# A change to a kernel

A Trainium2 kernel in raw Bass. Each change is traced through the code before it is run; then its result is given, and at the end why.

## The inputs

From the reference program:

~~~python
D_MODEL = 1024
BATCH = 1
SEQ = 256
DEPTH = 2
GRID_W = 64
CTX_LEN = 256
A_WIDTH = D_MODEL // 4
A_GROUPS = 4
A_GDIM = A_WIDTH // A_GROUPS
CHUNK = 128
B_HEAD_DIM = 64
B_HEADS = (D_MODEL // 2) // B_HEAD_DIM
B_KV_HEADS = B_HEADS // 4
B_WIDTH = B_HEADS * B_HEAD_DIM
WINDOW = 128
BLOCK = 128
C_V_DIM = 64
C_QK_DIM = C_V_DIM // 2
C_HEADS = (D_MODEL // 4) // C_V_DIM
C_WIDTH = C_HEADS * C_V_DIM
Q_BLOCK = 128
MIX_WIDTH = A_WIDTH + B_WIDTH + C_WIDTH
PROJ_SIZES = (2 * A_WIDTH, B_WIDTH, B_KV_HEADS * B_HEAD_DIM, B_KV_HEADS * B_HEAD_DIM,
              C_HEADS * 2 * C_QK_DIM, C_HEADS * 2 * C_QK_DIM, C_WIDTH)
PROJ_WIDTH = sum(PROJ_SIZES)
D_FF = 256 * ((8 * D_MODEL // 3 + 255) // 256)
CONV_W = 3
ROPE_BASE = 10000.0
EPS = 1e-6
N_MIXERS = 2
N_HEADS = 8
KV_HEADS = 2
GROUP = N_HEADS // KV_HEADS
HEAD_DIM = D_MODEL // N_HEADS
Q_DIM = N_HEADS * HEAD_DIM
KV_DIM = KV_HEADS * HEAD_DIM
AXIS_DIM = HEAD_DIM // 2
AXIS_PAIRS = AXIS_DIM // 2
D_FF_2 = 2816
def setup_inputs(seed=0):
    out = dict(first_inputs(seed))
    for name, value in second_inputs(seed + 1).items():
        if name != "x":
            out[name + "_2"] = value
    return out
def setup_inputs(seed=0):
    import zlib
    import numpy as np
    out = dict(_drawn_inputs(seed))
    spreads = {}
    factors = {'b_ada': 3.798,
     'norm1_g': 8.0,
     'norm2_g': 8.0,
     'a_bs': 8.0,
     'b_qnorm': 8.0,
     'b_knorm': 8.0,
     'b_sink': 8.0,
     'c_qnorm': 8.0,
     'c_knorm': 8.0,
     'c_lam': 8.0,
     'c_subln': 56.928,
     'conv_b': 8.0,
     'g_pre_mix_2': 3.428,
     'g_post_mix_2': 21.528,
     'g_post_ffn_2': 23.712,
     'g_q_2': 21.843,
     'g_k_2': 23.475,
     'b_pool_2': 64.0,
     'pool_scale_2': 29.264,
     'conv_b_2': 28.447,
     'b_mod_2': 3.312,
     'g_pre_ffn_2': 7.162}
    for name, (base, spread) in spreads.items():
        noise = np.random.default_rng([zlib.crc32(name.encode()), seed]).standard_normal(out[name].shape)
        drawn = base * np.exp(spread * noise) if base else spread * noise
        out[name] = __import__('jax').numpy.asarray(drawn.astype(out[name].dtype))
    for name, factor in factors.items():
        out[name] = (out[name] * factor).astype(out[name].dtype)
    return out
~~~

## The kernel

This version passes the check below. Parts that the changes do not touch are left out, as marked.

~~~python
import math
from contextlib import ExitStack
import numpy as np
import concourse.bass as bass
from concourse import mybir
F32, F32R, BF16 = mybir.dt.float32, mybir.dt.float32r, mybir.dt.bfloat16
ALU = mybir.AluOpType
ACT = mybir.ActivationFunctionType
AX = mybir.AxisListType
P = 128
D = 1024
KT = D // P
# ... lines 13 to 16 left out
NLAYER = 4
IS_L = [True, True, False, False]
TN = [512, 512, 512, 256]
TT = [512, 256, 256, 256]
LAM_INIT = [0.8 - 0.6 * math.exp(-0.3 * i) for i in range(2)]
NEG = -float(2 ** 100)
NPROJ = [16, 16, 12, 4]
# ... lines 24 to 27 left out
LAYER_BLOCKS = [NPROJ[l] + NOUT[l] + NUP + NDOWN for l in range(NLAYER)]
BASE = [sum(LAYER_BLOCKS[:l]) for l in range(NLAYER + 1)]
# ... lines 30 to 32 left out
TPROJ = [17, 16, 12, 8]
LAYER_TILES = [TPROJ[l] + NOUT[l] + NUP + KT for l in range(NLAYER)]
TBASE = [sum(LAYER_TILES[:l]) for l in range(NLAYER + 1)]
# ... lines 36 to 40 left out
L_QK = ["ck0", "ck1", "cq0", "cq1", "bk", "bq0", "bq1", "bq2", "bq3"]
S_PROJ = ["k0", "k1"] + [f"q{h}" for h in range(8)] + ["v0", "v1"]
S_QK = ["k0", "k1"] + [f"q{h}" for h in range(8)]
# ... lines 44 to 81 left out
def qk_kind(l, name):
    if IS_L[l]:
        kind = name[0]
# ... lines 85 to 87 left out
def stat_cols(l):
# ... lines 89 to 91 left out
    for n in names:
        kind, nh, nt, _ = qk_kind(l, n)
# ... lines 94 to 98 left out
def build(nc, A):
    ctx = ExitStack()
    with ctx:
# ... lines 102 to 125 left out
        NT = sb("NT", [P, 2, 512], at=yat + 4096)
# ... lines 127 to 164 left out
        VV = sb("VV", [P, 4, 384], at=w0 + 51200)
        AU = sb("AU", [P, 2, 512], at=w0 + 57344)
        AV = sb("AV", [P, 4, 256], at=w0 + 61440)
        OT = sb("OT", [P, 4, 768], at=w0 + 65536)
        TAB = sb("TAB", [P, 1536], at=w0 + 77824)
        WST = sb("WST", [P, 4, P], at=w0 + 83968)
        BS = sb("BS", [P, 2, P], at=w0 + 86016)
# ... lines 172 to 183 left out
        banks = [ctx.enter_context(nc.psum_tensor(f"B{i}", [P, 512], F32)) for i in range(8)]
        GB, MODP, STAT, RB = banks[4], banks[5], banks[6], banks[7]
        def sem(name):
            return ctx.enter_context(nc.semaphore(name))
# ... lines 188 to 190 left out
        hi_done, lo_done, blk_used, drained = sem("hi_done"), sem("lo_done"), sem("blk_used"), sem("drained")
# ... lines 192 to 204 left out
        qsq, qstat, qrs, qrr, qre, qrb, qnorm, qrot, qrope, chain = (
            sem("qsq"), sem("qstat"), sem("qrs"), sem("qrr"), sem("qre"), sem("qrb"), sem("qnorm"), sem("qrot"),
            sem("qrope"), sem("chain"))
        vn_ready, amix, amul, a_hi, bfc = sem("vn_ready"), sem("amix"), sem("amul"), sem("a_hi"), sem("bfc")
        qc_hi, qc_lo, av_rs = sem("qc_hi"), sem("qc_lo"), sem("av_rs")
        stacked = [sem(f"stacked{q}") for q in range(4)]
        sc_mm, nm_done, p_done, pd_done, pt_mm, pt_ev, pv_mm = (sem("sc_mm"), sem("nm_done"), sem("p_done"),
                                                                sem("pd_done"), sem("pt_mm"), sem("pt_ev"),
                                                                sem("pv_mm"))
# ... lines 214 to 255 left out
        qk_names = [L_QK, L_QK, S_QK]
        def items(l):
            out, grp = [], 0
            for qt in range(TT[l] // P):
                for h in range(8):
                    val = lambda kt, h=h: SV[:, kt, P * (h // 4):P * (h // 4) + P]
                    out.append(dict(h=h, qt=qt, keys=(0, 512), q=2 + h, k=h // 4, val=val, grp=grp, n=len(out),
                                    last=h % 4 == 3, first=h % 4 == 0))
# ... lines 264 to 268 left out
        def slots(l):
            out, nq = [], TT[l] // P
            for j in range(8 * nq):
                qt, h, kind = j // 8, j % 8 // 2, "cb"[j % 2]
                S = dict(j=j, kind=kind, qt=qt, h=h, keys=(0, 512) if qt < 2 else (256, 512), u=2 * j, first=h == 0,
                         last=h == 3, grp=2 * qt + (kind == "b"), n=[3 * (j // 2)])
# ... lines 275 to 289 left out
        OB = {"c": banks[6], "b": banks[7]}
# ... lines 291 to 296 left out
        def proj_tiles(l):
            names, out, b = proj_names[l], [], 0
            while b < len(names):
# ... lines 300 to 307 left out
                for q in range(0, nq, per):
                    out.append(dict(b=b, name=name, blocks=blocks, qs=list(range(q, q + per)), last=q + per == nq))
                b += blocks
            assert len(out) == TPROJ[l]
            return out
# ... lines 313 to 318 stand in the diff
            return [q if 0 <= q < nqk else None for q in (slot - 1, slot - (3 if IS_L[l] else 2))]
        def mixes(l):
            nq = TT[l] // P
            return ([("b", qt, banks[(0, 1, 4)[qt] if qt < nq - 1 else 5]) for qt in range(nq)]
                    + [("c", h, banks[6 + h]) for h in range(nq // 2)])
        STEPS = [None, None, {4 * j + 8: [j] for j in range(4)}]
        MIXES = [mixes(0), mixes(1)]
        NMIX = [len(MIXES[0]), len(MIXES[1]), 4]
        assert mt_base == [0, NMIX[0], NMIX[0] + NMIX[1]]
        def mix_out(l, j, T):
            kind, k, bank = MIXES[l][j]
# ... lines 330 to 332 left out
        OUT_BANKS = [[2, 3, 0, 1], [2, 3, 0, 1], [0, 1, 2, 3]]
# ... lines 334 to 404 left out
        def _(gp):
# ... lines 406 to 416 left out
            def tables(l):
                if l:
                    gp.wait_ge(blk_used, BASE[l])
# ... lines 420 to 440 left out
            def proj(l):
                for i in range(NSLOT[l]):
# ... lines 443 to 446 left out
                    root, _ = lagged(l, i)
# ... lines 448 to 500 left out
        def _(act):
            act_f = nc.scalar.activation
            def hi_split(n4, s, kts):
                act.wait_ge(raw_ready[s], 16 * n4 + 16)
                if not (isinstance(n4, int) and n4 == 0):
                    act.wait_ge(blk_used, 4 * n4 - 3 + s)
                act_f(WH[s][:, 0:kts, :], RAW[s][:, 0:kts, :], ACT.Copy).then_inc(hi_done, 1)
            def ahead(n):
                if n + 4 < BASE[NLAYER]:
                    hi_split((n + 4) // 4, (n + 4) % 4, block_kts(n + 4))
            def row_out(g):
# ... lines 512 to 519 left out
                act_f(ROW[:], GB[:], ACT.Copy).then_inc(gb_ev, 1)
            def first_squares(kt):
# ... lines 522 to 525 left out
                act_f(SQ[:, kt % 2, :] if kt else ACC[:], X[:, kt, :], ACT.Square).then_inc(acc_sq, 1)
            def late_squares(key, c):
                l, which = key
                r = ROUND[key]
                if which[0] == "p":
                    act.wait_ge(drained, TBASE[l] + 2 * c + 2)
# ... lines 532 to 536 left out
                act_f(SQ[:, c % 2, :].rearrange("p (a b) -> p a b", b=256), src, ACT.Square).then_inc(sq_ready, 2)
            def roots(key):
# ... lines 539 to 544 left out
                act_f(RS[:, 0:nt], STAT[:, 0:nt], ACT.Sqrt, scale=1.0 / D, bias=epsc).then_inc(rs_ready, 1)
# ... lines 546 to 575 left out
            def warm(func):
                act_f(WARM[:, warmed[0]:warmed[0] + 1], epsc, func)
                warmed[0] += 1
            def tile_squares(l, which, m, a, bank):
# ... lines 580 to 582 left out
                first = isinstance(m, int) and m == 0
# ... lines 584 to 586 left out
                if not IS_L[l]:
                    act_f(out, bank[:, 0:t], ACT.Square).then_inc(acc_sq, 1)
                    return
                act.wait_ge(drained, (TOUT0[l] if which == "out" else TDOWN0[l]) + m + 1)
                if isinstance(m, int):
                    act_f(out, X[:, m, 0:t], ACT.Square).then_inc(acc_sq, 1)
                else:
                    act_f(SQ[:, a:a + 1, 0:t], X[:, bass.ds(m, 1), 0:t], ACT.Square).then_inc(acc_sq, 1)
            warmed = [0]
            def proj(l):
# ... lines 597 to 599 left out
                for i in range(NSLOT[l]):
                    q = i - QS[l]
                    if IS_L[l] and 0 <= q - 4 < 4:
                        k, t = q - 4, proj_tokens(l, L_QK[q - 4])
                        act.wait_ge(qnorm, nq + k + 1)
                        for h in range(2 * (k % 2), 2 * (k % 2) + 2):
                            act_f((SCKH if k < 2 else SCQ)[:, h, 0:t], QC[k][:, 0:t], ACT.Copy).then_inc(qc_hi, 1)
                    if IS_L[l] and q == 2:
# ... lines 608 to 616 stand in the diff
                        else:
                            part += 1
                            act.wait_ge(tile_mm, part)
                        if name in qk_names[l]:
                            if nq + q >= 2:
                                act.wait_ge(qstat, nq + q - 1)
                            act_f(SQ[:, q % 2, 0:t], bank[:, 0:t], ACT.Square).then_inc(qsq, 1)
                            act_f(qk_tile(l, q)[:, 0:t], bank[:, 0:t], ACT.Copy, scale=vec(l, qk_kind(l, name)[3])
                                  ).then_inc(drained, 1)
                        elif name[:2] == "au":
                            act_f(AU[:, int(name[2]), 0:t], bank[:, 0:t], ACT.Gelu_apprx_tanh).then_inc(drained, 1)
                        else:
                            to = {"bv": VV, "av0": AV, "v0": SV}[name]
                            nqs, w = len(T["qs"]), P * T["blocks"]
                            act_f(to[:, T["qs"][0]:T["qs"][0] + nqs, :],
                                  bank[:, 0:nqs * w].rearrange("p (a b) -> p a b", b=w),
                                  ACT.Gelu_apprx_tanh if name == "av0" else ACT.Copy).then_inc(drained, 1)
                    root, _ = lagged(l, i)
                    if root is not None:
                        name = qk_names[l][root]
                        kind, nh, nt, _ = qk_kind(l, name)
                        c, w = col[name], nh * nt
# ... lines 639 to 645 stand in the diff
                        row_out({(0, 7): 1, (0, 15): 2, (1, 5): 5, (2, 8): 7}[l, i])
                    if IS_L[l] and i == 5:
                        act.wait_ge(tab_in[l], 48)
                        for k in range(3):
                            src = ident if k == 0 else TAB[:, LT[f"mask{k - 1}"]:LT[f"mask{k - 1}"] + P]
                            ins = act_f(BFC[:, k, :], src, ACT.Copy)
                        ins.then_inc(bfc, 1)
            def copy_pt(l, i, nk):
# ... lines 654 to 656 left out
                act_f(PTS[:, i % 2, 0:nk], banks[2 + i % 2][:, 0:nk], ACT.Copy).then_inc(pt_ev, 1)
            def weave(l):
                S, nq = SLOTS[l], TT[l] // P
                ub, ib = total(NUNIT, l), total(NITEM, l)
                def exps(s):
# ... lines 662 to 670 left out
                    if s["kind"] == "b" and s["last"]:
                        g = s["qt"]
                        act.wait_ge(sink_in, g + 1 + (4 if l else 0))
                        act_f(SM[:, 8 * g:8 * g + 8], SM[:, 8 * g:8 * g + 8], ACT.Exp).then_inc(sink_exp, 1)
                def gated_hi(b):
                    act.wait_ge(amul, 2 * l + b + 1)
                    act_f(HH[:, b, 0:TT[l]], AU[:, b, 0:TT[l]], ACT.Copy).then_inc(a_hi, 1)
# ... lines 678 to 681 left out
                def mix_hi(j):
                    out, src = mix_out(l, j, HH)
                    act.wait_ge(mt_mm, mt_base[l] + j + 1)
                    if MIXES[l][j][0] == "c":
                        ins = act_f(out, src, ACT.Copy, scale=LAM[:, l, 3:4])
                    else:
                        ins = act_f(out, src, ACT.Copy)
                    ins.then_inc(m_hi, 1)
                for j in range(len(S) + 2):
                    if j >= 2:
                        s = S[j - 2]
                        for i in s["n"]:
# ... lines 694 to 701 stand in the diff
                for j in range(nq - 1, NMIX[l]):
                    mix_hi(j)
            def attention(l):
                its = ITEMS[l]
                ub, ib = total(NUNIT, l), total(NITEM, l)
                def exps(it):
# ... lines 708 to 711 left out
                    act_f(PB[:, u % 4, :], SBANK[u % 3][:], ACT.Exp, bias=SM[:, 320 + u:321 + u], scale=-1.0,
                          accum_out=SM[:, 384 + u:385 + u]).then_inc(p_done, 1)
                def mix_hi(j):
                    qt, c, n, m = mix_groups(l)[j]
                    act.wait_ge(mt_mm, mt_base[l] + j + 1)
                    act_f(HH[:, m:m + n, P * qt:P * qt + P], banks[5][:].rearrange("p (a b) -> p a b", b=P),
                          ACT.Copy).then_inc(m_hi, 1)
                for j in range(len(its) + 8):
                    if 2 <= j < len(its) + 2:
# ... lines 721 to 726 stand in the diff
                for m in range(NOUT[l]):
                    n = OUT0[l] + m
                    bank = banks[OUT_BANKS[l][m % 4]]
                    if m == 6:
                        warm(ACT.Sqrt)
                    if not IS_L[l]:
                        act.wait_ge(blk_used, n + 1)
                        tile_squares(l, "out", m, m % 2, bank)
                        act_f(YB[:, m, :], bank[:, 0:256], ACT.Copy, scale=DER[:, 2, m, 0:1]).then_inc(drained, 1)
# ... lines 736 to 739 left out
            def w_up(l):
                t = TT[l]
                def body(i, last):
                    for j in range(2):
# ... lines 744 to 752 left out
                        act.wait_ge(blk_used, 4 * n4 + s0 + 1)
                        act_f(yg, banks[s0][:, 0:t], ACT.Identity, scale=g_w(1), bias=cbg).then_inc(affine, 1)
                        split(n4, s0, last)
                        act.wait_ge(drained, TUP0[l] + 4 * i + s0 + 1)
                        act_f(yg, yg, ACT.Silu).then_inc(silu_done, 1)
                        act.wait_ge(blk_used, 4 * n4 + s0 + 2)
                        if IS_L[l]:
# ... lines 760 to 763 left out
                            act_f(yv, banks[s0 + 1][:, 0:t], ACT.Identity, scale=v_w, bias=cbv).then_inc(affine, 1)
# ... lines 765 to 767 left out
                        else:
                            act.wait_ge(drained, TUP0[l] + 4 * i + s0 + 2)
                        mid = MIDH[t][:, pair, :] if isinstance(i, int) else MIDH[t][:, bass.ds(pair, 1), :]
                        act_f(mid, yv if isinstance(i, int) else Y[:, 2 * j + 1:2 * j + 2, 0:t], ACT.Copy).then_inc(
# ... lines 772 to 776 left out
            def w_down(l):
                def body(i, last):
                    if last:
                        warm(ACT.Sqrt)
                    for a in range(2):
                        for s in range(4):
                            n4 = DOWN0[l] // 4 + 2 * i + a
                            act.wait_ge(blk_used, 4 * n4 + s + 1)
                            if s == 3 and not IS_L[l]:
# ... lines 786 to 792 left out
                                act_f(yb, src, ACT.Copy, scale=gate).then_inc(drained, 1)
# ... lines 794 to 805 left out
            act_f(CV[:, 0:4 * KT], CV[:, 0:4 * KT], ACT.Silu).then_inc(cv_ready, 1)
            for l in range(2):
                act.wait_ge(lam_dots, l + 1)
                act_f(LAM[:, l, 0:2], LAM[:, l, 0:2], ACT.Exp).then_inc(lam_exp, 1)
# ... lines 810 to 814 left out
            for l in range(NLAYER):
# ... lines 816 to 823 left out
                else:
                    act.wait_ge(gw_used, unit_index(10, 3) + 1)
                    for g in range(4):
                        act.wait_ge(pooled, g + 1)
                        act_f(HH[:, 2 * g:2 * g + 2, 0:256], HG[:, 2 * g:2 * g + 2, :], ACT.Copy).then_inc(pool_hi, 1)
# ... lines 829 to 840 left out
        def _(dve):
            v = nc.vector
            links = [0]
            def link(ins):
                ins.then_inc(chain, 1)
                links[0] += 1
                dve.wait_ge(chain, links[0])
# ... lines 848 to 851 left out
            def ahead(n):
                if n + 4 < BASE[NLAYER]:
                    lo_split((n + 4) // 4, (n + 4) % 4, block_kts(n + 4))
            def mod_apply(g, second):
# ... lines 856 to 859 left out
                v.tensor_tensor(m, m, t, ALU.add).then_inc(mod_add, 1)
# ... lines 861 to 876 left out
            def norm(key):
# ... lines 878 to 886 left out
                if which[0] == "p":
# ... lines 888 to 901 left out
                    def add_back(c):
                        dve.wait_ge(post_t, base // 2 + c + 1)
                        x = X[:, 2 * c:2 * c + 2, 0:256]
                        v.tensor_tensor(x, x, NORM[256][:, 2 * (c % 2):2 * (c % 2) + 2, :], ALU.add).then_inc(resid, 2)
# ... lines 906 to 942 left out
            def proj(l):
# ... lines 944 to 946 left out
                def v_squares():
                    n = TT[l] // P
                    dve.wait_ge(drained, TBASE[l] + QS[l])
                    v.tensor_tensor(AVS[:, 0:n, :], AV[:, 0:n, :], AV[:, 0:n, :], ALU.mult).then_inc(av_sq, 1)
                    dve.wait_ge(av_sq, 2 * l + 1)
                    v.tensor_reduce(SM[:, 240:240 + 4 * n], AVS[:, 0:n, :].rearrange("p a (g c) -> p (a g) c", c=64),
                                    AX.X, ALU.add).then_inc(av_sq, 1)
                def v_means():
                    n = TT[l] // P
                    dve.wait_ge(av_rs, l + 1)
                    link(v.reciprocal(SM[:, 224:224 + 4 * n], SM[:, 104:104 + 4 * n]))
# ... lines 958 to 963 stand in the diff
                    dve.wait_ge(qrot, nq + q + 1)
                    x = qk_tile(l, q)[:, 0:256]
                    v.tensor_tensor(NT[:, q % 2, 0:256], banks[3][:, 0:256], TAB[:, tab[ss]:tab[ss] + 256], ALU.mult)
                    link(v.tensor_tensor(x, x, TAB[:, tab[cc]:tab[cc] + 256], ALU.mult))
                    v.tensor_tensor(x, x, NT[:, q % 2, 0:256], ALU.add).then_inc(qrope, 1)
                for i in range(NSLOT[l]):
                    root, norm_q = lagged(l, i)
                    k = i - QS[l] - 4
# ... lines 972 to 978 left out
                    if norm_q is not None:
                        nt = qk_kind(l, names[norm_q])[2]
                        dve.wait_ge(qrb, nq + norm_q + 1)
                        dve.wait_ge(qrope, nq + norm_q + 1)
                        x = qk_tile(l, norm_q)[:, 0:nt * P]
                        v.tensor_tensor(x, x, RB[:, 0:nt * P], ALU.mult).then_inc(qnorm, 1)
                    if root is not None:
                        if root == 0:
                            dve.wait_ge(tab_in[l], 48 if IS_L[l] else 16)
                        rope(root)
                    if root is not None:
                        _, nh, nt, _ = qk_kind(l, names[root])
                        c = col[names[root]]
                        dve.wait_ge(qrs, nq + root + 1)
# ... lines 993 to 999 stand in the diff
                        mod_apply({(0, 10): 1, (1, 4): 4, (1, 9): 5, (2, 11): 7}[l, i], l // 2)
            def weave(l):
                S, nq = SLOTS[l], TT[l] // P
                ub, ib, gbs = total(NUNIT, l), total(NITEM, l), total(NGROUP, l)
                def minima(s):
# ... lines 1005 to 1013 left out
                    if s["kind"] == "b":
# ... lines 1015 to 1017 left out
                        if s["last"]:
                            dve.wait_ge(nm_done, ub + s["u"] + 2)
                            g = s["qt"]
                            v.tensor_tensor(SM[:, 8 * g:8 * g + 8], SM[:, 314 + at:322 + at], vec(l, "sink", 0, 8),
                                            ALU.add).then_inc(sink_in, 1)
                def combine(s):
# ... lines 1024 to 1030 left out
                    v.scalar_tensor_tensor(out=PB[:, u % 4, 0:nk], in0=PB[:, (u + 1) % 4, 0:nk],
                                           scalar=SM[:, 465 + at:466 + at], in1=PB[:, u % 4, 0:nk], op0=ALU.mult,
                                           op1=ALU.add).then_inc(pd_done, 1)
                def group(s):
                    qt, bank = s["qt"], OB[s["kind"]]
                    dve.wait_ge(pv_mm, ib + s["n"][-1] + 1)
                    if s["kind"] == "b":
# ... lines 1038 to 1042 left out
                        v.tensor_tensor(OT[:, qt, 0:512].rearrange("p (h c) -> p h c", c=64),
                                        bank[:, 0:512].rearrange("p (h c) -> p h c", c=64),
                                        SM[:, 64 + 8 * k:72 + 8 * k].unsqueeze(2).broadcast_to((P, 8, 64)),
                                        ALU.mult).then_inc(group_out, 1)
                        return
                    u0 = s["at"] - 6
                    v.tensor_tensor(OT[:, qt, 512:768].rearrange("p (h c) -> p h c", c=64),
                                    bank[:, 0:256].rearrange("p (h c) -> p h c", c=64),
                                    SM[:, 464 + u0:472 + u0:2].unsqueeze(2).broadcast_to((P, 4, 64)),
                                    ALU.mult).then_inc(group_out, 1)
# ... lines 1053 to 1055 left out
                    link(v.tensor_tensor(NT[:, 0, 0:256], OT[:, qt, 512:768], OT[:, qt, 512:768], ALU.mult))
                    v.tensor_reduce(SM[:, 528 + 4 * qt:532 + 4 * qt],
                                    NT[:, 0, 0:256].rearrange("p (h c) -> p h c", c=64), AX.X,
                                    ALU.add).then_inc(c_sq, 1)
                def means():
                    dve.wait_ge(c_rs, l + 1)
                    link(v.reciprocal(SM[:, 560:560 + 4 * nq], SM[:, 544:544 + 4 * nq]))
                    for h in range(nq // 2):
                        o = OT[:, 2 * h:2 * h + 2, 512:768].rearrange("p a (h c) -> p a h c", c=64)
# ... lines 1065 to 1077 stand in the diff
                                    ALU.subtract).then_inc(a_lo, 1)
                def mix_lo(j):
                    out, src = mix_out(l, j, HL)
                    hi = mix_out(l, j, HH)[0].bitcast(F32)
                    dve.wait_ge(m_hi, mt_base[l] + j + 1)
                    if MIXES[l][j][0] == "c":
                        ins = v.scalar_tensor_tensor(out=out, in0=src, scalar=LAM[:, l, 3:4], in1=hi, op0=ALU.mult,
# ... lines 1085 to 1090 left out
                for j in range(len(S) + 4):
                    if j >= 4 and S[j - 4]["last"]:
                        group(S[j - 4])
                    if j < len(S):
# ... lines 1095 to 1104 stand in the diff
                        for k in range(nq - 1):
                            mix_lo(k)
                means()
                for k in range(nq - 1, NMIX[l]):
                    mix_lo(k)
            def attention(l):
# ... lines 1111 to 1116 left out
                def group(it):
# ... lines 1118 to 1121 left out
                    v.tensor_tensor(SOT[:, qt, c:c + 512].rearrange("p (h c) -> p h c", c=P),
                                    OBANK[g % 2][:, 0:512].rearrange("p (h c) -> p h c", c=P),
                                    SM[:, 464 + u0:468 + u0].unsqueeze(2).broadcast_to((P, 4, P)),
                                    ALU.mult).then_inc(group_out, 1)
                def mix_lo(j):
                    qt, c, n, m = mix_groups(l)[j]
                    dve.wait_ge(m_hi, mt_base[l] + j + 1)
                    v.tensor_tensor(HL[:, m:m + n, P * qt:P * qt + P], banks[5][:].rearrange("p (a b) -> p a b", b=P),
                                    HH[:, m:m + n, P * qt:P * qt + P].bitcast(F32), ALU.subtract).then_inc(m_lo, 1)
                for j in range(len(its) + 8):
                    if j < len(its):
                        minima(its[j])
                    if 4 <= j < len(its) + 4 and its[j - 4]["last"]:
# ... lines 1135 to 1140 stand in the diff
                for s in range(segs[TT[l]]):
                    cols = slice(256 * s, 256 * s + 256)
                    if isinstance(m, int):
                        x, g, y = X[:, m, cols], mod(l, part, m, s), bank[:, cols]
                    else:
                        x = X[:, bass.ds(m, 1), cols]
                        g = MOD[:, bass.ds(48 * l + 8 * part + m, 1), s:s + 1].rearrange("p a b -> p (a b)")
                        y = bank[:, cols].unsqueeze(1)
                    ins = v.scalar_tensor_tensor(out=x, in0=y, scalar=g, in1=x, op0=ALU.mult, op1=ALU.add)
                ins.then_inc(drained, 1)
            def accumulate(l, which, m, a):
# ... lines 1152 to 1155 left out
                v.tensor_tensor(ACC[:, 0:t], ACC[:, 0:t], SQ[:, a, 0:t], ALU.add).then_inc(acc_done, 1)
            def w_out(l):
                for m in range(NOUT[l]):
                    if IS_L[l]:
                        dve.wait_ge(blk_used, OUT0[l] + m + 1)
# ... lines 1161 to 1167 left out
            def w_up(l):
# ... lines 1169 to 1172 left out
                def body(i, last):
                    for j in range(2):
# ... lines 1175 to 1182 left out
                        def taps(which):
# ... lines 1184 to 1186 left out
                            v.scalar_tensor_tensor(out=y[:, :, 1:256], in0=b[:, :, 0:255], scalar=w(0, which),
                                                   in1=y[:, :, 1:256], op0=ALU.mult, op1=ALU.add).then_inc(tap0, 1)
                            dve.wait_ge(tap0, affine_base(l) + per * pair + which + 1)
                            v.scalar_tensor_tensor(out=y[:, :, 0:255], in0=b[:, :, 1:256], scalar=w(2, which),
                                                   in1=y[:, :, 0:255], op0=ALU.mult, op1=ALU.add).then_inc(drained, 1)
# ... lines 1192 to 1194 left out
                        if IS_L[l]:
                            taps(1)
                            dve.wait_ge(silu_done, pg + 1)
                            dve.wait_ge(drained, TUP0[l] + 4 * i + s0 + 2)
                            v.tensor_tensor(yv, yv, yg, ALU.mult).then_inc(prod, 1)
                        else:
                            dve.wait_ge(silu_done, pg + 1)
                            dve.wait_ge(blk_used, 4 * n4 + s0 + 2)
                            v.tensor_tensor(yv, banks[s0 + 1][:, 0:t], yg, ALU.mult).then_inc(drained, 1)
# ... lines 1204 to 1213 left out
            def weigh(n):
# ... lines 1215 to 1218 left out
                if n % 16 < 2:
                    v.tensor_scalar(acc, WINV[n % 6][:], c, None, ALU.mult).then_inc(weighed_v, 1)
                else:
                    dve.wait_ge(weighed_v, n - 1)
                    v.scalar_tensor_tensor(out=acc, in0=WINV[n % 6][:], scalar=c, in1=acc, op0=ALU.mult,
                                           op1=ALU.add).then_inc(weighed_v, 1)
            def w_down(l):
                def body(i, last):
                    for a in range(2):
                        for s in range(4):
                            n4 = DOWN0[l] // 4 + 2 * i + a
                            if s == 3 and IS_L[l]:
                                dve.wait_ge(blk_used, 4 * n4 + s + 1)
# ... lines 1232 to 1331 left out
        def _(pe):
            mm = nc.tensor.matmul
# ... lines 1334 to 1344 left out
            def products_tok(s, blocks, bank, qs):
                w = P * blocks
                for j, q in enumerate(qs):
                    cols = slice(P * q, P * q + P)
                    out = bank[:, w * j:w * j + w].rearrange("p (a b) -> p a b", b=P)
                    for k in range(8):
                        wh, wl = WHI[:, s:s + blocks, k, :], WLO[:, s:s + blocks, k, :]
                        mm(out, HH[:, k, cols], wh, start=k == 0, stop=False)
                        mm(out, HH[:, k, cols], wl, start=False, stop=False)
                        ins = mm(out, HL[:, k, cols], wh, start=False, stop=k == 7)
                return ins
# ... lines 1356 to 1420 left out
            def proj(l):
# ... lines 1422 to 1425 left out
                def sums(q):
                    kind, nh, nt, _ = qk_kind(l, names[q])
                    pe.wait_ge(qsq, nq + q + 1)
                    if nq + q:
                        pe.wait_ge(qrs, nq + q)
# ... lines 1431 to 1442 left out
                def rotate(q):
                    kind = qk_kind(l, names[q])[0]
                    c = {"b": LT["perm64"], "c": LT["perm32"], "s": ST["perm128"]}[kind]
                    pe.wait_ge(drained, TBASE[l] + QS[l] + q + 1)
                    if q:
# ... lines 1448 to 1458 stand in the diff
                            ins = products(n % 4, 8, bank, proj_tokens(l, T["name"]),
                                           ready=(nl_ready, base) if i == 0 else None)
                        else:
                            ins = products_tok(n % 4, T["blocks"], bank, T["qs"])
                        if T["last"]:
                            ins.then_inc(blk_used, T["blocks"])
                        else:
                            ins.then_inc(tile_mm, 1)
                    root, spr = lagged(l, i)
                    if root is not None:
                        sums(root)
                        if root == 0:
                            pe.wait_ge(tab_in[l], 48 if IS_L[l] else 16)
                        rotate(root)
                    if (l, i) in ((0, 9), (1, 3), (1, 8), (2, 10)):
                        mod_turn({(0, 9): 1, (1, 3): 4, (1, 8): 5, (2, 10): 7}[l, i])
                    if l == 0 and i < 16:
                        mod_unit(1 + i // 8, i % 8)
                    if l == 2 and i in (2, 4, 7):
# ... lines 1478 to 1483 stand in the diff
                if i >= 2:
                    pe.wait_ge(pt_ev, total(NITEM, l) + i - 1)
                for k in range(nk // P):
                    ins = nc.tensor.transpose(banks[2 + i % 2][:, P * k:P * k + P], PB[:, u % 4, P * k:P * k + P], ident)
                ins.then_inc(pt_mm, 1)
            def weave(l):
                S, nq = SLOTS[l], TT[l] // P
                ub, ib, gbs = total(NUNIT, l), total(NITEM, l), total(NGROUP, l)
                qb = total([9, 9, 10], l)
                def scores(s):
# ... lines 1494 to 1505 left out
                    for k, u in enumerate(us):
                        ins = mm(SB[u % 4][:, 0:b - a], QKB[64 * k:64 * k + 64, 1 + h, P * qt:P * qt + P],
# ... lines 1508 to 1510 left out
                    if qt < 2:
                        c = P * (1 - qt)
                        for u in us:
# ... lines 1514 to 1519 stand in the diff
                        else:
                            pe.wait_ge(p_done, ub + s["u"] + k + 1)
                        turn(l, i, s["u"] + k, s["keys"][1] - s["keys"][0])
                def values(s):
# ... lines 1524 to 1544 stand in the diff
                        pe.wait_ge(group_out, gbs + 2 * k + 2)
                        pe.wait_ge(p_done, ub + (len(S) - 1 if bank in (banks[0], banks[1]) else len(S)) * 2)
                        for a in range(4):
                            ins = nc.tensor.transpose(bank[:, P * a:P * a + P], OT[:, k, P * a:P * a + P], ident)
                    else:
                        pe.wait_ge(group_out, gbs + 2 * nq)
                        pe.wait_ge(ot_ready, total([2, 1], l) + k + 1)
                        for q in range(2):
                            for a in range(2):
                                c = 512 + P * a
# ... lines 1555 to 1572 stand in the diff
                        values(S[j - 3])
                    if 2 <= j < len(S) + 2:
                        turns(S[j - 2])
                    if j >= len(S) and j - len(S) < nq - 1:
# ... lines 1577 to 1590 left out
            def attention(l):
# ... lines 1592 to 1594 left out
                pe.wait_ge(drained, TBASE[l] + TPROJ[l])
                pe.wait_ge(qnorm, nq + len(qk_names[l]))
# ... lines 1597 to 1640 left out
            def w_out(l):
# ... lines 1642 to 1646 left out
                for m in range(8):
                    n = OUT0[l] + m
                    pe.wait_ge(lo_done, n + 1)
                    if m >= 4:
                        pe.wait_ge(drained, TOUT0[l] + m - 3)
                    products(n % 4, 8, banks[OUT_BANKS[l][m % 4]], TT[l], first=m >= len(begun),
                             ks=begun[m] if m < len(begun) else None).then_inc(blk_used, 1)
# ... lines 1654 to 1658 left out
            def w_up(l):
                t = TT[l]
                def body(i, last):
                    n4 = UP0[l] // 4 + i
                    for s in range(4):
                        pe.wait_ge(lo_done, 4 * n4 + s + 1)
                        pe.wait_ge(drained, TUP0[l] + 4 * i + s - 3)
                        products(s, 8, banks[s], t, ready=(nl_ready, nbase) if s == 0 else None).then_inc(blk_used, 1)
# ... lines 1667 to 1840 left out
~~~

## The check

Each version is built for the chip and then run in the instruction-level simulator with its race detector on. The run must end, and the outputs must be finite and agree with the reference within bounds. A version can fail by a data race, a semaphore race, a deadlock, NaN or inf, wrong values, a read of memory that it has not written, or a refusal by the build. The simulator fills memory that was never written with NaN and refuses most reads of bytes that still belong to an earlier tile.

## Change 1, to the kernel above

~~~diff
--- before.py
+++ after.py
@@ -313,6 +313,11 @@
         TILES = [proj_tiles(l) for l in range(3)]
         QS = [next(i for i, T in enumerate(TILES[l]) if T["name"] == qk_names[l][0]) for l in range(3)]
         NSLOT = [max(TPROJ[l], QS[l] + len(qk_names[l]) + 3) for l in range(3)]
+        def tile_bank(l, i):
+            if IS_L[l] and i >= TPROJ[l] - 2:
+                return banks[3 if i == TPROJ[l] - 2 else 2]
+            return banks[i % 3]
+        LATE_SPLITS = [{2 + 2 * b: BASE[l] + NPROJ[l] - n + b for b in range(n)} for l, n in enumerate((3, 3, 2))]
         PART0 = [sum(not T["last"] for m in range(l) for T in TILES[m]) for l in range(3)]
         def lagged(l, slot):
             nqk, slot = len(qk_names[l]), slot - QS[l]
@@ -608,9 +613,9 @@
                         act.wait_ge(av_sq, 2 * l + 2)
                         act_f(SM[:, 104:104 + TT[l] // 32], SM[:, 240:240 + TT[l] // 32], ACT.Sqrt, scale=1.0 / 64,
                               bias=epsc).then_inc(av_rs, 1)
-                    if i < TPROJ[l]:
+                    if i < TPROJ[l] - IS_L[l]:
                         T = TILES[l][i]
-                        name, n, bank = T["name"], BASE[l] + T["b"], banks[i % 3]
+                        name, n, bank = T["name"], BASE[l] + T["b"], tile_bank(l, i)
                         t = proj_tokens(l, name)
                         if T["last"]:
                             act.wait_ge(blk_used, n + T["blocks"])
@@ -639,7 +644,9 @@
                         act.wait_ge(qstat, nq + root + 1)
                         act_f(SM[:, c:c + w], STAT[:, c:c + w], ACT.Sqrt, scale=1.0 / {"b": 64, "c": 32, "s": P}[kind],
                               bias=epsc).then_inc(qrs, 1)
-                    if i < TPROJ[l] and TILES[l][i]["last"]:
+                        if root == len(qk_names[l]) - 1:
+                            warm(ACT.Exp)
+                    if i < TPROJ[l] - 1 and TILES[l][i]["last"]:
                         for b in range(TILES[l][i]["blocks"]):
                             ahead(BASE[l] + TILES[l][i]["b"] + b)
                     if (l, i) in ((0, 7), (0, 15), (1, 5), (2, 8)):
@@ -694,8 +701,13 @@
                             copy_pt(l, i, s["keys"][1] - s["keys"][0])
                     if j < len(S):
                         exps(S[j])
-                    if j in (3, 4):
-                        gated_hi(j - 3)
+                    if j == 1:
+                        act.wait_ge(blk_used, BASE[l] + NPROJ[l])
+                        act_f(VV[:, TN[l] // P - 1, :], tile_bank(l, TPROJ[l] - 1)[:, 0:384], ACT.Copy).then_inc(drained, 1)
+                    if j in LATE_SPLITS[l]:
+                        ahead(LATE_SPLITS[l][j])
+                    if j in (7, 8):
+                        gated_hi(j - 7)
                 for j in range(nq - 1):
                     mix_hi(j)
                 mean_roots()
@@ -721,6 +733,8 @@
                         copy_pt(l, its[j - 2]["n"], 512)
                     if j < len(its):
                         exps(its[j])
+                    if j in LATE_SPLITS[l]:
+                        ahead(LATE_SPLITS[l][j])
                     for k in STEPS[l].get(j - 1, []):
                         mix_hi(k)
             def w_out(l):
@@ -958,6 +972,14 @@
                     o = AV[:, 0:n, :].rearrange("p a (g c) -> p (a g) c", c=64)
                     v.tensor_tensor(o, o, SM[:, 224:224 + 4 * n].unsqueeze(2).broadcast_to((P, 4 * n, 64)),
                                     ALU.mult).then_inc(vn_ready, 1)
+                def gated(b):
+                    t = TT[l]
+                    dve.wait_ge(amix, 2 * l + b + 1)
+                    dve.wait_ge(qrope, nq + 9)
+                    link(v.tensor_tensor(NT[:, b, 0:t].rearrange("p (a c) -> p a c", c=P),
+                                         STAT[:, 0:t].rearrange("p (a c) -> p a c", c=P),
+                                         BS[:, b, :].unsqueeze(1).broadcast_to((P, t // P, P)), ALU.add))
+                    v.tensor_tensor(AU[:, b, 0:t], AU[:, b, 0:t], NT[:, b, 0:t], ALU.mult).then_inc(amul, 1)
                 def rope(q):
                     kind = qk_kind(l, names[q])[0]
                     tab, cc, ss = {"b": (LT, "c64", "s64"), "c": (LT, "c32", "s32"), "s": (ST, "c128", "s128")}[kind]
@@ -993,7 +1015,9 @@
                         v.reciprocal(SM[:, 120 + c:120 + c + nh * nt], SM[:, c:c + nh * nt]).then_inc(qrr, 1)
                     if IS_L[l] and i - QS[l] in (1, 3):
                         v_squares() if i - QS[l] == 1 else v_means()
-                    if i < TPROJ[l] and TILES[l][i]["last"]:
+                    if IS_L[l] and i - QS[l] in (10, 11):
+                        gated(i - QS[l] - 10)
+                    if i < TPROJ[l] - 1 and TILES[l][i]["last"]:
                         for b in range(TILES[l][i]["blocks"]):
                             ahead(BASE[l] + TILES[l][i]["b"] + b)
                     if (l, i) in ((0, 10), (1, 4), (1, 9), (2, 11)):
@@ -1065,13 +1089,6 @@
                         r = SM[:, 560 + 8 * h:568 + 8 * h].rearrange("p (a h) -> p a h", a=2)
                         v.tensor_tensor(o, o, r.unsqueeze(3).broadcast_to((P, 2, 4, 64)), ALU.mult).then_inc(
                             ot_ready, 1)
-                def gated(b):
-                    t = TT[l]
-                    dve.wait_ge(amix, 2 * l + b + 1)
-                    link(v.tensor_tensor(NT[:, b, 0:t].rearrange("p (a c) -> p a c", c=P),
-                                         banks[6 + b][:, 0:t].rearrange("p (a c) -> p a c", c=P),
-                                         BS[:, b, :].unsqueeze(1).broadcast_to((P, t // P, P)), ALU.add))
-                    v.tensor_tensor(AU[:, b, 0:t], AU[:, b, 0:t], NT[:, b, 0:t], ALU.mult).then_inc(amul, 1)
                 def gated_lo(b):
                     dve.wait_ge(a_hi, 2 * l + b + 1)
                     v.tensor_tensor(HL[:, b, 0:TT[l]], AU[:, b, 0:TT[l]], HH[:, b, 0:TT[l]].bitcast(F32),
@@ -1095,10 +1112,10 @@
                         minima(S[j])
                     if 1 <= j <= len(S) and S[j - 1]["kind"] == "c":
                         combine(S[j - 1])
-                    if j in (1, 2):
-                        gated(j - 1)
-                    if j in (4, 5):
-                        gated_lo(j - 4)
+                    if j - 1 in LATE_SPLITS[l]:
+                        ahead(LATE_SPLITS[l][j - 1])
+                    if j in (8, 9):
+                        gated_lo(j - 8)
                     if j == 6:
                         derive(l, 1)
                     if j == len(S) + 2:
@@ -1135,6 +1152,8 @@
                         group(its[j - 4])
                     if j == 6:
                         derive(l, 2)
+                    if j - 1 in LATE_SPLITS[l]:
+                        ahead(LATE_SPLITS[l][j - 1])
                     for k in STEPS[l].get(j - 1, []):
                         mix_lo(k)
             def residual(l, part, m, bank):
@@ -1448,11 +1467,25 @@
                         pe.wait_ge(qrope, nq + q)
                     mm(banks[3][:, 0:256], TAB[:, c:c + P], qk_tile(l, q)[:, 0:256], start=True,
                        stop=True).then_inc(qrot, 1)
+                def gated_mix(b):
+                    if b:
+                        pe.wait_ge(amul, 2 * l + 1)
+                    else:
+                        pe.wait_ge(vn_ready, l + 1)
+                        pe.wait_ge(qrs, nq + 9)
+                    for t in range(TT[l] // P):
+                        for e in range(2):
+                            g = 2 * b + e
+                            ins = mm(STAT[64 * e:64 * e + 64, P * t:P * t + P], AV[:, t, 64 * g:64 * g + 64],
+                                     WST[:, g, :], start=True, stop=True)
+                    ins.then_inc(amix, 1)
                 for i in range(NSLOT[l]):
-                    if i < TPROJ[l]:
+                    if i < TPROJ[l] - IS_L[l]:
                         T = TILES[l][i]
-                        n, bank = BASE[l] + T["b"], banks[i % 3]
+                        n, bank = BASE[l] + T["b"], tile_bank(l, i)
                         pe.wait_ge(lo_done, n + T["blocks"])
+                        if IS_L[l] and i == TPROJ[l] - 2:
+                            pe.wait_ge(qrope, nq + 9)
                         if i >= 3:
                             pe.wait_ge(drained, TBASE[l] + i - 2)
                         if T["qs"] is None:
@@ -1478,6 +1511,8 @@
                         mod_unit(7, {2: 5, 4: 6, 7: 7}[i])
                     if spr is not None:
                         spread(spr)
+                    if IS_L[l] and i - QS[l] in (10, 11):
+                        gated_mix(i - QS[l] - 10)
                 if l == 0:
                     mod_turn(2)
             def turn(l, i, u, nk):
@@ -1514,6 +1549,8 @@
                             mm(SB[u % 4][:, c:c + P], BFC[:, 0, :], BFC[:, 1 + qt, :], start=False,
                                stop=True).then_inc(sc_mm, 1)
                 def turns(s):
+                    if s["j"] == 0:
+                        pe.wait_ge(drained, TBASE[l] + TPROJ[l])
                     for k, i in enumerate(s["n"]):
                         if s["kind"] == "c":
                             pe.wait_ge(pd_done, total([16, 8], l) + s["j"] // 2 + 1)
@@ -1524,21 +1561,18 @@
                     a, b = s["keys"]
                     if s["first"] and s["qt"]:
                         pe.wait_ge(group_out, gbs + s["grp"] - 1)
-                    elif s["first"]:
-                        pe.wait_ge(amul, 2 * l + 1 + (s["kind"] == "b"))
+                    elif s["first"] and s["kind"] == "c":
+                        pe.wait_ge(amul, 2 * l + 2)
                     for c, vals, i in zip(s["cols"], s["vals"], s["n"]):
                         pe.wait_ge(pt_ev, ib + i + 1)
                         for k in range((b - a) // P):
                             ins = mm(OB[s["kind"]][:, c:c + 64], PTS[:, i % 2, P * k:P * k + P], vals[a // P + k],
                                      start=k == 0, stop=k == (b - a) // P - 1)
                         ins.then_inc(pv_mm, 1)
-                def gated_mix(b):
-                    for t in range(nq):
-                        for e in range(2):
-                            g = 2 * b + e
-                            ins = mm(banks[6 + b][64 * e:64 * e + 64, P * t:P * t + P], AV[:, t, 64 * g:64 * g + 64],
-                                     WST[:, g, :], start=True, stop=True)
-                    ins.then_inc(amix, 1)
+                def last_tile():
+                    T = TILES[l][-1]
+                    pe.wait_ge(drained, TBASE[l] + TPROJ[l] - 2)
+                    products_tok((BASE[l] + T["b"]) % 4, 3, tile_bank(l, TPROJ[l] - 1), T["qs"]).then_inc(blk_used, 3)
                 def mix(j):
                     kind, k, bank = MIXES[l][j]
                     if kind == "b":
@@ -1555,18 +1589,16 @@
                                 ins = nc.tensor.transpose(bank[:, 256 * a + P * q:256 * a + P * q + P],
                                                           OT[:, 2 * k + q, c:c + P], ident)
                     ins.then_inc(mt_mm, 1)
-                pe.wait_ge(vn_ready, l + 1)
-                pe.wait_ge(qrs, qb + 9)
-                gated_mix(0)
-                pe.wait_ge(drained, TBASE[l] + TPROJ[l])
+                pe.wait_ge(drained, TBASE[l] + 14)
                 for q in range(4):
                     pe.wait_ge(stacked[q], (128 if q < 2 else 64) * (l + 1))
                 for j in range(len(S) + 3):
                     if j == 1:
                         pe.wait_ge(qnorm, qb + 9)
-                        gated_mix(1)
                         pe.wait_ge(bfc, l + 1)
                         pe.wait_ge(mod_add, (3, 6)[l])
+                    if j == 2:
+                        last_tile()
                     if j < len(S):
                         scores(S[j])
                     if j >= 3:
~~~

### Trace

**Step 1. Inventory, in diff order.**
- `tile_bank` is added: for `IS_L` layers, tile TPROJ-2 goes to bank 3 and tile TPROJ-1 to bank 2. `LATE_SPLITS` is added.
- ACT proj stops before the last L tile and takes its bank from `tile_bank`.
- ACT gains `warm(ACT.Exp)` after the last root, and `ahead` skips the last tile.
- ACT weave: j==1 drains the last tile into `VV[:, 3, :]`. Late `ahead` calls are added, and `gated_hi` moves from j 3,4 to 7,8.
- ACT attention gains late `ahead`.
- DVE proj gains `gated`, reading STAT (bank 6) instead of banks 6 and 7, called at i-QS 10,11. Its `ahead` skips the last tile.
- DVE weave loses `gated`, moves `gated_lo` to 8,9 and gains late `ahead`. DVE attention gains late `ahead`.
- PE proj gains `gated_mix` into STAT, the `tile_bank` choice and a `qrope` wait.
- PE weave: `turns` gains a `drained` wait, `values` changes its `amul` wait, `last_tile` is added at j==2, and the opening waits change.

**Step 2. Tile layout.** L blocks are nine q/k blocks, au0, au1, av0 (2) and bv (3), which makes 16. At 384 columns bv takes one token tile per bank, so 4 tiles. Layer 0 has 9+2+2+4 = 17 and layer 1 has 9+2+1+4 = 16, both matching TPROJ. The name order is left out. `last_tile` passes 3 blocks and the drain is 384 wide, so bv is last. `v_squares` waits `TBASE[l] + QS[l]` before reading AV, so av0 precedes the q/k tiles.

**Step 3. Tile TPROJ-2 in bank 3.** Bank 3 belongs to `rotate`. Can the PE wait `qrope, nq + 9` come before the rotation it needs? `rotate(8)` is issued at i = QS+9. QS is at most 17-4-9 = 4 in layer 0, giving slot 13 against tile slot 15. In layer 1 it is at most 3, giving slot 12 against 14. DVE runs `rope(8)` at the same slots, and its last read of bank 3 precedes the increment. No cycle and no overlap.

**Step 4. Banks at the start of weave.** The wait is `drained >= TBASE + 14`, so tiles 0..13 are out. In layer 0, tiles 12 and 13 used banks 0 and 1, tile 14 bank 2 and tile 15 bank 3. In layer 1, tile 14 is already the bank 3 tile. `mix` treats banks 0 and 1 as free one slot early, which fits u=0,1 in banks 0,1 and u=2,3 in 4,5. The SB list itself is left out. Scores at j=0 therefore meet drained banks.

**Step 5. `last_tile`.** It waits `drained >= TBASE + TPROJ - 2`. That is 15 in layer 0, so tile 14 has left bank 2. In layer 1 it is 14, and tile 11, the previous bank 2 user, is out. Weight slot: BASE is a multiple of 4, so (BASE+13)%4 = 1 and slots 1..3 are read. `lo_done` for these blocks was awaited in proj by the first bv tile, since n and blocks are the same.

**Step 6. Does the ACT/PE handoff close a cycle?** ACT runs exps(S0), exps(S1), then waits `blk_used, BASE + NPROJ`. PE issues scores 0 and 1, then `last_tile` at j==2, before `scores(S[2])` and `turns(S[0])`. ACT drains and reaches TBASE+TPROJ. PE then passes the new wait in `turns`, which precedes the first transposes into banks 2,3 and the first `values` at j=3. Both the PSUM reuse and the VV[:, 3] read are covered by that wait. `tile_mm` counts only the three non-last bv tiles, so `part` is unchanged.

**Step 7. Overwrites of `last_tile` operands.** HH: `gated_hi` at j 7,8 follows the ACT wait on `blk_used` at j==1, which shows the matmuls finished. HL: `gated_lo` waits `a_hi`. Weights: `ahead(BASE+13)` at j=2 splits block BASE+17 into slot 1 and waits blk_used >= BASE+14, and 16 is already held. The DVE twins run at j=3,5,7, one trip later, in order. PB is now written by exps(S0) while HH/HL are still needed. Its address is left out, so nothing can be concluded against it.

**Step 8. STAT reuse.** `sums` writes STAT and ACT roots read it. `gated_mix(0)` waits `qrs, nq + 9`, after all nine reads, plus `vn_ready`. Those are the two waits that preceded it in weave. `gated_mix(1)` overwrites STAT after `amul >= 2l+1`, incremented after gated(0)'s linked STAT read. `values` for c (bank 6) waits `amul, 2l+2`. For b (bank 7 = RB), the last reader is DVE's RB multiply, and `qnorm, qb + 9` at j==1 covers it; the `amul` wait is not needed there any more. Every matmul of `sums` and `gated_mix` is a single start/stop group, so cleared has_written bits harm none of their sums.

**Step 9. Progress in slots QS+10 and QS+11.** PE at QS+10 runs spread(7), then gated_mix(0). DVE does norm_q 7, then gated(0). At QS+11, PE issues its tile, spread(8), then gated_mix(1), while DVE does norm 8 and gated(1). For layer 0 with QS=4 these are slots 14 and 15 of 17; layer 1 with QS=3 has 13 and 14 of 16. All are inside NSLOT, and each wait has an earlier producer.

**Step 10. AU, BS, WST and NT.** Before, all drains preceded the DVE reads through PE's full `drained` wait. Is AU written before gated now? If au0 and au1 precede q/k, `v_squares`' wait covers them. ACT's bfc step at i == 5 and the new Exp warm after the last root (a Gelu after it would spoil it) fit QS=4 in layer 0, which puts au first. The deciding list is left out. BS and WST come under `tab_in[l], 48`, awaited by DVE and PE at root 0. NT was last used by rope; `qrope, nq + 9` shows those reads done, and `link` orders the new write before its read. The operands are one PSUM and one SBUF input, legal for VectorE. NT's upper halves are written earlier than before, and any alias there is not printed.

**Step 11. Layer 2.** v is 2 blocks in two tiles, 10+2 = 12. `ahead` skips tile 11, whose blocks are BASE+10 and BASE+11; `LATE_SPLITS[2]` = {2: BASE+10, 4: BASE+11} supplies them once each. PE finished them in proj, so blk_used is met. `IS_L` False subtracts 0, so the tile loops are unchanged.

**Step 12. The extra warms.** `warm` takes a fresh WARM column each call, and three more calls are made. WARM's width is left out, so no overflow can be shown. Table choice affects time only.

**Step 13. Weighing.** No printed line yields a fault. The riskiest new access is `last_tile` reading HH/HL and writing bank 2 inside weave; it is closed by ACT's `blk_used` wait at j==1 and by `turns`' `drained` wait. Residual risk lies in unseen aliases of PB and NT, the WARM width and the position of au. The forecast is a pass.

Verdict before the run: it passes the check (chance of passing: 77 in 100).

### Result

The version passed the check. It also gave the right result on a Trainium2 chip.

## Why change 1 passed

A near version failed with a data race:

~~~text
PsumBankConflict: PSUM bank conflict (core 0): Activation READ(B2) and the earlier PE WRITE(B2) both use PSUM bank 2, partitions 0-31, and nothing orders them: the earlier instruction is PE instruction #685 and engine Activation is only synchronized with PE instructions through #677.
Prior Instruction I-7681 :  PE Matmult out=[dt.float32@B2_set+384:[[512, 128], [1, 128]]] in=[dt.float32@CST_66_set:[[209, 128], [1, 128]], dt.float32@PB_120_set+384:[[2048, 128], [1, 128]]] start_tensor_calc=True stop_tensor_calc=True is_transpose=True tile_size=(128, 128) tile_position=(0, 0)  update:S[pt_mm]++1
[cut]
~~~

From that version to this one:

~~~diff
--- before.py
+++ after.py
@@ -1550,4 +1550,6 @@
                                stop=True).then_inc(sc_mm, 1)
                 def turns(s):
+                    if s["j"] == 0:
+                        pe.wait_ge(drained, TBASE[l] + TPROJ[l])
                     for k, i in enumerate(s["n"]):
                         if s["kind"] == "c":
@@ -1562,5 +1564,4 @@
                     elif s["first"] and s["kind"] == "c":
                         pe.wait_ge(amul, 2 * l + 2)
-                        pe.wait_ge(drained, TBASE[l] + TPROJ[l])
                     for c, vals, i in zip(s["cols"], s["vals"], s["n"]):
                         pe.wait_ge(pt_ev, ib + i + 1)
~~~

The delicate place is bank 2 inside `weave`. `tile_bank` puts the last L tile there, `last_tile` fills it on PE at j == 2, and ACT empties it with `act_f(VV[:, TN[l] // P - 1, :], tile_bank(l, TPROJ[l] - 1)[:, 0:384], ACT.Copy)`. In the same PE trip `turns(S[0])` transposes item 0 into `banks[2 + i % 2]`, which is bank 2 again.

The item's own `pd_done` wait follows from `exps(S[0])`, which ACT runs before the copy. The `pt_ev` wait starts only at i >= 2. Neither covers the copy. The line that does is `pe.wait_ge(drained, TBASE[l] + TPROJ[l])` in `turns` for j == 0.

The near version had that wait in `values`, first reached at j == 3, after the transposes. Its message names this pair: an Activation READ(B2) against a PE transpose written to B2 from `PB`, updating `pt_mm`, with Activation synchronized only through PE #677 and the transpose at #685. That the READ is the `VV` copy is likely; its instruction is not printed.

The rule is in the message, and the Trainium skill's PSUM page agrees: two engines on one bank and quadrant need ordering. The moved wait still precedes `values`, so `VV[:, 3, :]` stays covered too.

The trace in hindsight. Step 6 decided it: it placed the new `turns` wait before "the first transposes into banks 2,3", the spot where the near version failed.

One statement there is false: "`tile_mm` counts only the three non-last bv tiles". In layer 0 av0 takes two tiles and the first is not last, so the count is four; layer 1 has three. Proj increments `tile_mm` for all of them, so the conclusion stands.

Steps 4, 7, 10 and 12 left the SB list, the `PB` and `NT` addresses, the au position and the `WARM` width open. The pass shows no fault from them in the simulator, and the chip run gave the right result; neither prints the values.

To carry over. When a projection tile's drain is deferred into a later phase, find the first later write to its PSUM bank, here a transpose rather than the use of the drained data, and check that the drain wait stands before that write.
